# A change to a kernel

A Trainium2 kernel in Tile. Each change is traced through the code before it is run; then its result is given, and at the end why.

## The inputs

From the reference program:

~~~python
D_MODEL = 2048
BATCH = 1
SEQ = 256
DEPTH = 1
MIX_WIDTH = D_MODEL
ATTN_WIDTH = MIX_WIDTH // 2
SSM_WIDTH = MIX_WIDTH - ATTN_WIDTH
HEAD_DIM = 64
N_Q_HEADS = ATTN_WIDTH // HEAD_DIM
KV_RATIO = 8
N_KV_HEADS = N_Q_HEADS // KV_RATIO
KV_DIM = N_KV_HEADS * HEAD_DIM
WINDOW = 128
SSM_GROUP = 16
N_SSM_GROUPS = SSM_WIDTH // SSM_GROUP
STATE = 64
IN_COLS = ATTN_WIDTH + 2 * KV_DIM + SSM_WIDTH
D_FF = ((8 * D_MODEL // 3 + 255) // 256) * 256
CONV_WIDTH = 3
EPS = 1e-6
NEG = -1e30
kernel_name = "hybrid_swa_s5_convffn_sandwich_adaln"
_drawn_inputs = setup_inputs
def setup_inputs(seed: int = 0) -> dict:
    key = jax.random.key(seed)
    ks = jax.random.split(key, 32)
    nrm = jax.random.normal
    G, P, H = N_SSM_GROUPS, STATE, SSM_GROUP
    return {
        "x": nrm(ks[0], (BATCH, SEQ, D_MODEL), jnp.float32),
        "c": nrm(ks[1], (BATCH, D_MODEL), jnp.float32),
        "w_ada": nrm(ks[2], (DEPTH, D_MODEL, 6 * D_MODEL), jnp.float32) * (0.5 * D_MODEL ** -0.5),
        "b_ada": nrm(ks[3], (DEPTH, 6 * D_MODEL), jnp.float32) * 0.02,
        "g_pre_mix": 1.0 + 0.1 * nrm(ks[4], (DEPTH, D_MODEL), jnp.float32),
        "g_post_mix": 1.0 + 0.1 * nrm(ks[5], (DEPTH, D_MODEL), jnp.float32),
        "w_in": nrm(ks[6], (DEPTH, D_MODEL, IN_COLS), jnp.float32) * D_MODEL ** -0.5,
        "attn_sinks": nrm(ks[7], (DEPTH, N_Q_HEADS), jnp.float32),
        "lam_re": -0.5 + 0.01 * nrm(ks[8], (DEPTH, G, P), jnp.float32),
        "lam_im": jnp.pi * jnp.arange(P, dtype=jnp.float32)[None, None, :]
                  + 0.01 * nrm(ks[9], (DEPTH, G, P), jnp.float32),
        "log_step": jax.random.uniform(ks[10], (DEPTH, G), jnp.float32,
                                       minval=math.log(1e-3), maxval=math.log(1e-1)),
        "ssm_b_re": nrm(ks[11], (DEPTH, G, P, H), jnp.float32) * (2 * H) ** -0.5,
        "ssm_b_im": nrm(ks[12], (DEPTH, G, P, H), jnp.float32) * (2 * H) ** -0.5,
        "ssm_c_re": nrm(ks[13], (DEPTH, G, H, P), jnp.float32) * 0.5,
        "ssm_c_im": nrm(ks[14], (DEPTH, G, H, P), jnp.float32) * 0.5,
        "ssm_d": nrm(ks[15], (DEPTH, G, H), jnp.float32),
        "w_glu": nrm(ks[16], (DEPTH, SSM_WIDTH, SSM_WIDTH), jnp.float32) * SSM_WIDTH ** -0.5,
        "g_attn_out": 1.0 + 0.1 * nrm(ks[17], (DEPTH, ATTN_WIDTH), jnp.float32),
        "g_ssm_out": 1.0 + 0.1 * nrm(ks[18], (DEPTH, SSM_WIDTH), jnp.float32),
        "w_out": nrm(ks[19], (DEPTH, MIX_WIDTH, D_MODEL), jnp.float32) * MIX_WIDTH ** -0.5,
        "g_pre_ffn": 1.0 + 0.1 * nrm(ks[20], (DEPTH, D_MODEL), jnp.float32),
        "g_post_ffn": 1.0 + 0.1 * nrm(ks[21], (DEPTH, D_MODEL), jnp.float32),
        "w_up": nrm(ks[22], (DEPTH, D_MODEL, 2 * D_FF), jnp.float32) * D_MODEL ** -0.5,
        "conv_w": nrm(ks[23], (DEPTH, CONV_WIDTH, 2 * D_FF), jnp.float32) * CONV_WIDTH ** -0.5,
        "conv_b": nrm(ks[24], (DEPTH, 2 * D_FF), jnp.float32) * 0.01,
        "w_down": nrm(ks[25], (DEPTH, D_FF, D_MODEL), jnp.float32) * D_FF ** -0.5,
    }
def setup_inputs(seed=0):
    import zlib
    import numpy as np
    out = dict(_drawn_inputs(seed))
    spreads = {}
    factors = {'attn_sinks': 3.227, 'lam_re': 8.0, 'conv_b': 7.389}
    for name, (base, spread) in spreads.items():
        noise = np.random.default_rng([zlib.crc32(name.encode()), seed]).standard_normal(out[name].shape)
        drawn = base * np.exp(spread * noise) if base else spread * noise
        out[name] = __import__('jax').numpy.asarray(drawn.astype(out[name].dtype))
    for name, factor in factors.items():
        out[name] = (out[name] * factor).astype(out[name].dtype)
    return out
~~~

## The kernel

This version passes the check below. Parts that the changes do not touch are left out, as marked.

~~~python
import math
from contextlib import ExitStack
import concourse.bass as bass
import concourse.tile as tile
from concourse import mybir
from concourse._compat import with_exitstack
F32 = mybir.dt.float32
F32R = mybir.dt.float32r
AF = mybir.ActivationFunctionType
ALU = mybir.AluOpType
AX = mybir.AxisListType
PSUM = bass.MemoryType.PSUM
DRAM = bass.MemoryType.DRAM
P = 128
D = 2048
KD = D // P
S = 256
FF = 5632
KF = FF // P
HD = 64
T = 8
NC = S // T
NQ = 32
SH = 16
EPS = 1e-6
NEG = -1e30
LATE = 11
DV = (2, 3)
MAGIC = 12582912.0
TWO_PI = 2.0 * math.pi
TP1 = 6.28125
# ... lines 32 to 42 stand in the diff
               ("g_attn", 8), ("g_ssm", 8), ("sinks", 16), ("lam_re", 32), ("lam_im", 32), ("log_step", 32)):
    C1[_n] = (_off, _w)
    _off += _w
C1W = _off
C1A = C1["lam_re"][0]
def dap(ap, offset, dims):
    return bass.AP(tensor=ap.tensor, offset=ap.offset + offset, ap=[list(d) for d in dims])
@with_exitstack
def decoder_layer(ctx: ExitStack, tc: tile.TileContext, i, out):
    nc = tc.nc
    ctx.enter_context(tc.manual_schedule(engines={mybir.EngineType.SP}))
    V, A, G, PE = nc.vector, nc.scalar, nc.gpsimd, nc.tensor
# ... lines 55 to 67 left out
    const = ctx.enter_context(tc.tile_pool(name="const", bufs=1, reuse_waits="tile"))
    rawp = ctx.enter_context(tc.tile_pool(name="rawp", bufs=6, reuse_waits="tile"))
    keep = ctx.enter_context(tc.tile_pool(name="keep", bufs=1, reuse_waits="tile"))
    dram = ctx.enter_context(tc.tile_pool(name="dram", bufs=1, space=DRAM))
    psum = ctx.enter_context(tc.tile_pool(name="psum", bufs=1, space=PSUM))
    def bank(b, name):
        return psum.tile([P, 512], F32, tag=f"b{b}", name=name)
    cnt = [0]
    def raw(src, cols, name, q=None):
        cnt[0] += 1
        t = rawp.tile([P, 2048], F32, tag="raw", name=f"{name}_{cnt[0]}")
        (q or nc.sync).dma_start(t[:, :cols], src)
        return t
    c1 = const.tile([P, C1A], F32, name="c1")
    nc.sync.dma_start(c1, i["consts"][:, :C1A])
    def col(name):
        o_, w_ = C1[name]
        return c1[:, o_:o_ + w_]
    ident = col("ident")
# ... lines 87 to 92 left out
    stat = const.tile([P, 64], F32, name="stat")
    neg_half = const.tile([P, 2], F32, name="neg_half")
    V.memset(neg_half, -0.5)
    ones = const.tile([P, 32], F32, name="ones")
    V.memset(ones, 1.0)
    sel = const.tile([P, 1], F32, name="sel")
    V.reduce_sum(sel, ident[:, ::32], axis=AX.X)
    csil = const.tile([P, KD], F32, name="csil")
    A.activation(csil, col("cT"), AF.Exp, scale=-1.0)
    V.tensor_scalar_add(csil, csil, 1.0)
    V.reciprocal(csil, csil)
    V.tensor_mul(csil, csil, col("cT"))
    s0 = ExitStack()
    s0.enter_context(tc.manual_schedule(engines={mybir.EngineType.Pool}))
# ... lines 107 to 113 stand in the diff
    bp1 = const.tile([P, 6 * KD], F32, name="bp1")
# ... lines 115 to 128 stand in the diff
    def rstd_of(dst, sums, width, n):
        V.tensor_scalar(dst, sums, 1.0 / n, EPS, ALU.mult, ALU.add)
        G.tensor_tensor(dst, dst, neg_half[:, :width], ALU.pow)
    def act_scale(dst, src, s_):
        A.activation(dst, src, AF.Copy, scale=s_)
    act = ctx.enter_context(tc.tile_pool(name="act", bufs=1, reuse_waits="tile"))
    s1 = ExitStack()
    s1p = ExitStack()
    p1 = s1.enter_context(tc.tile_pool(name="p1", bufs=1, reuse_waits="tile"))
    p2b = s1.enter_context(tc.tile_pool(name="p2b", bufs=1, reuse_waits="tile"))
    p2 = s1p.enter_context(tc.tile_pool(name="p2", bufs=1, reuse_waits="tile", side="right"))
    hT = [act.tile([P, 8, S], F32, tag=f"A{j}", name=f"hT{j}") for j in range(2)]
    xsq = p1.tile([P, 2, D], F32, tag="Z0", name="xsq")
    czd = p2.tile([P, 2048], F32, tag="X", name="czd")
    rbc = czd[:, 1664:1664 + S]
    for tt in range(2):
        V.tensor_tensor_reduce(xsq[:, tt], x0[:, tt], x0[:, tt], 1.0, 0.0, ALU.mult, ALU.add, accum_out=stat[:, tt:tt + 1])
    t1 = p1.tile([P, 4096], F32, tag="Z1", name="t1")
# ... lines 147 to 160 left out
    G.tensor_tensor(edt, e_col, log_dt, ALU.pow)
    rstd_of(stat[:, 2:4], stat[:, 0:2], 2, D)
    for tt in range(2):
        for k in range(0, KD, 4):
            ps = bank(4 + (k // 4) % 2, "ps_xt")
            for kk in range(4):
                PE.transpose(ps[:, kk * P:(kk + 1) * P], x0[:, tt, (k + kk) * P:(k + kk + 1) * P], ident)
            A.copy(hT[k // 8][:, k % 8:k % 8 + 4, tt * P:(tt + 1) * P], ps.rearrange("p (a b) -> p a b", a=4))
    def norm_rows(dst, r, ps):
        for tt in range(2):
            diag = xsq[:, 0, tt * P:(tt + 1) * P]
# ... lines 172 to 183 stand in the diff
    ld_win(0)
    ld_ada(1)
    b_in = tmp1(2, NQ, SH)
    nc.sync.dma_start(b_in, i["ssm_b"])
    b_re, b_im = b_in[:, 0], b_in[:, 1]
    mag, ang, nn, rr, ab, sn, cs = (tmp1(NQ) for _ in range(7))
    dt = edt
    V.tensor_mul(mag, lr, dt)
    G.tensor_tensor(mag, e_col, mag, ALU.pow)
# ... lines 193 to 204 left out
    A.activation(cs, ab, AF.Sin, scale=-1.0, bias=half_pi)
# ... lines 206 to 225 left out
    den, t0, am1, fr, fi = (tmp1(NQ) for _ in range(5))
# ... lines 227 to 271 left out
        ps = bank(7, "ps_wt")
# ... lines 273 to 278 left out
    bd = p2b.tile([P, 2, NQ, 2 * SH], F32, tag="V", name="bd")
    G.memset(bd, 0.0)
    dd = p2.tile([P, 2, 3 * P], F32, tag="s", name="dd", bufs=2)[:, 0, :P].rearrange("p (a b) -> p a b", a=T)
    G.dma_start(dd, i["d_diag"])
    mask = p2.tile([P, 2 * P], F32, name="mask")
    G.dma_start(mask, i["mask"])
    c_in = czd[:, 0:1024].rearrange("p (a b c) -> p a b c", a=2, b=NQ)
    ztmp = czd[:, 1152:1664].rearrange("p (a b c) -> p a b c", a=QN, b=T)
    ld_win(1)
    nc.sync.dma_start(c_in, i["ssm_c"])
    Z = []
    def z_chunk(qc, e=G, ztmp=ztmp):
        if qc == 0:
            Z.extend(p1.tile([P, NQ, T, SH], F32, tag=f"Z{r}", name=f"Z{r}") for r in range(2))
        qs = slice(qc * QN, (qc + 1) * QN)
        pr, pi, pn = (pw[r][:, qs, :T] for r in range(3))
# ... lines 295 to 302 stand in the diff
    def ld_winb(k4):
        wb[k4] = raw(i["w_in_b"][k4], 2048, "winb")
    def proj_a(k, cts):
        hk = hT[k // 8][:, k % 8]
# ... lines 307 to 341 stand in the diff
        for k in range(-1, KD):
            n = k + 1
            if n == 2:
                sv = ExitStack()
                sv.enter_context(tc.manual_schedule(engines={mybir.EngineType.DVE}))
            turn = W_AT.index(k) if k in W_AT else None
            if 1 < n < KD:
# ... lines 349 to 363 stand in the diff
                    w_turn(turn, 0)
                proj_a(k, range(8, 11))
                if turn is not None:
                    w_turn(turn, 1)
                proj_a(k, range(11, 14))
            if n == 2:
                sc_re, sc_im, sc_t = a8[0][:, :, 0], a8[1][:, :, 1], a8[1][:, :, 0]
                G.tensor_copy(sc_re[:, :, 0], pw[0][:, :, T])
                G.tensor_copy(sc_im[:, :, 0], pw[1][:, :, T])
                for m in (1, 2, 4):
                    t = sc_t[:, :, :m]
                    sr = sc_re[:, :, m - 1:m].to_broadcast([P, NQ, m])
                    si = sc_im[:, :, m - 1:m].to_broadcast([P, NQ, m])
# ... lines 377 to 380 left out
                    G.tensor_sub(orr, orr, t)
                    G.tensor_mul(oi, zr, si)
                    G.tensor_mul(t, zi, sr)
                    G.tensor_add(oi, oi, t)
                G.tensor_copy(a8[0][:, :, 1], sc_re)
                G.tensor_scalar_mul(a8[1][:, :, 0], sc_im, -1.0)
            if n in W_AT:
                w_chunk(W_AT.index(n), V)
            if n == W_AT[-1] + 1:
                for g2 in range(2):
                    A.copy(bd[g2 * HD:(g2 + 1) * HD, :, :, g2 * SH:(g2 + 1) * SH], bb[g2 * HD:(g2 + 1) * HD])
                kd = p1.tile([P, P, T], F32, tag="bb", name="kd")
                ztmp2 = kd[:, :P // 2].rearrange("p (a b c) d -> p a b (c d)", a=QN, b=T)
            if n in Z_AT:
                z_chunk(Z_AT.index(n), V, ztmp2)
# ... lines 396 to 404 stand in the diff
        row = dram.tile(list(src.shape), F32, name=f"row_{cnt[0]}")
        nc.gpsimd.dma_start(row, src)
        return row
# ... lines 408 to 414 stand in the diff
    def proj_held(acc, held, tt, n):
        tk = slice(tt * P, (tt + 1) * P)
        half, n2 = n // 2, n % 2
        for _, kk, nk, hi, lo, wh, wl, of in held:
            if of == half:
                for a_, b_, last in ((hi, wh, False), (hi, wl, False), (lo, wh, True)):
                    PE.matmul(acc[tt * 4 + n], lhsT=a_[:, tk], rhs=b_[:, n2 * 512:(n2 + 1) * 512],
                              start=False, stop=(kk == nk - 1 and last))
    def proj_tokens(acc, kk, nk, hi, lo, wh, wl, half, tts=(0, 1)):
        for tt in tts:
            tk = slice(tt * P, (tt + 1) * P)
            for a_, b_, first, last in ((hi, wh, True, False), (hi, wl, False, False), (lo, wh, False, True)):
                for n2 in range(2):
                    PE.matmul(acc[tt * 4 + half * 2 + n2], lhsT=a_[:, tk], rhs=b_[:, n2 * 512:(n2 + 1) * 512],
                              start=(kk == 0 and first), stop=(kk == nk - 1 and last))
    s1m = ExitStack()
    s1m.enter_context(tc.manual_schedule(engines={mybir.EngineType.PE}))
# ... lines 432 to 446 stand in the diff
        pairs.append((ps[:, 2 * P:2 * P + 2], part, vec * KD + m))
    def cols():
        res, part, o = pairs.pop(0)
        ada_cols(part, 2, res)
        A.copy(ada[:, o:o + 2], res)
    accB = []
    def mm_winb(k4, kk):
        if k4 + kk == 0:
            accB.extend(bank(b, f"accB{b}") for b in (5, 6))
        wt = wb[k4]
        k = 4 * k4 + kk
        for ct in range(4):
            PE.matmul(accB[ct // 2][:, (ct % 2) * S:(ct % 2 + 1) * S], lhsT=wt[:, kk * 512 + ct * P:kk * 512 + (ct + 1) * P],
                      rhs=hT[k // 8][:, k % 8], start=(k == 0 and ct % 2 == 0), stop=(k == KD - 1), skip_group_check=True)
    uT = act.tile([P, 2, T, 4, NC], F32, tag="B0", name="uT")
    ud = dram.tile([2, T, SH, 8, 4 * NC], F32, name="ud")
    U = act.tile([P, 2, 8, 4, NC], F32, tag="B1", name="U")
    for b in range(4):
        m4 = 2 * b % 4
        (A.copy if b % 2 == 0 else V.tensor_copy)(
            uT[:, b // 2, ::-1, m4:m4 + 2].rearrange("p j m c -> p m j c"), accA[b].rearrange("p (m c j) -> p m j c", m=2, j=T))
# ... lines 468 to 471 left out
    kT = p2.tile([P, S], F32, name="kT")
    vT = p2.tile([P, 3 * P], F32, tag="pT", name="vT", bufs=2)[:, :S]
    A.copy(kT, accA[4][:, :S])
    A.copy(vT, accA[4][:, S:])
    qT = p2.tile([P, 8, S], F32, tag="X", name="qT")
    def q_tiles(b, e):
        e(qT[:, 2 * b:2 * b + 2].rearrange("p a b -> p (a b)"), (accA[5], accA[6], *accB)[b])
    q_tiles(0, V.tensor_copy)
# ... lines 480 to 493 stand in the diff
            for r in range(2):
                for q4 in range(4):
                    q = (half * 4 + q8) * 4 + q4
                    PE.matmul(ps[q4 * 32:(q4 + 1) * 32, q8 * P:(q8 + 1) * P], lhsT=bd[:, r, q],
                              rhs=Z[r][:, q].rearrange("p a b -> p (a b)"), start=(r == 0), stop=(r == 1),
# ... lines 499 to 511 stand in the diff
    def v_bank(vb):
        ps = bank((2, 3, 4, 7)[vb], "ps_v")
        for b4 in range(4):
            for q4 in range(4):
                q, g2 = vb * 8 + (b4 // 2) * 4 + q4, b4 % 2
                PE.matmul(ps[32 * q4:32 * q4 + 32, b4 * P:(b4 + 1) * P], lhsT=u_of(2 * q + g2),
                          rhs=W[:, q, :, g2 * HD:(g2 + 1) * HD], start=True, stop=True, tile_position=(0, 32 * q4),
                          skip_group_check=True)
        V.tensor_copy(vt(vb).rearrange("p (q r) (g s) -> p q r g s", q=2, g=2),
                      ps.rearrange("p (q g r s) -> p q r g s", q=2, g=2, r=2))
    def v_turn(vb):
        if vb == 0:
            Vs.append(p2b.tile([P, NQ, 2, NC], F32, tag="V", name="Vs"))
        ps = bank((2, 3, 4, 7)[vb], "ps_vtr")
# ... lines 526 to 532 left out
    def scan(n):
        XB = Vs[0].rearrange("p q r (b i) -> p q r b i", b=NB)
        for st in range(steps[0], steps[0] + n):
            if st < NI - 1:
                i_ = st + 1
                s1_, s2_ = st1[:, :, :, :NB], st2[:, :, :, :NB]
                V.tensor_mul(s1_, XB[:, :, :, :, i_ - 1], a8[0][:, :, :, :1].to_broadcast([P, NQ, 2, NB]))
                V.tensor_mul(s2_, XB[:, :, ::-1, :, i_ - 1], a8[1][:, :, :, :1].to_broadcast([P, NQ, 2, NB]))
                V.tensor_add(s1_, s1_, XB[:, :, :, :, i_])
                V.tensor_add(XB[:, :, :, :, i_], s1_, s2_)
            else:
                b_ = st - NI + 2
                c_ = XB[:, :, :, b_ - 1, NI - 1:NI]
                V.tensor_mul(st1, a8[0], c_.to_broadcast([P, NQ, 2, NI]))
                V.tensor_mul(st2, a8[1], c_[:, :, ::-1].to_broadcast([P, NQ, 2, NI]))
                V.tensor_add(st1, st1, st2)
                V.tensor_add(XB[:, :, :, b_], XB[:, :, :, b_], st1)
        steps[0] += n
    X2 = []
    CH = NC // 2
    def x2_half(ch):
        if ch == 0:
            X2.extend(act.tile([P, NQ // 2, 2, 2, NC], F32, tag=t, name=f"X2{t}") for t in ("A0", "B0"))
            for half in range(2):
                G.memset(X2[half], 0.0)
        c0 = max(ch * CH, 1)
        for half in range(2):
            for g2 in range(2):
                rows = slice(g2 * HD, (g2 + 1) * HD)
                (V.tensor_copy if ch and g2 else A.copy)(
                    X2[half][rows, :, :, g2, c0:(ch + 1) * CH],
                    Vs[0][rows, half * 16:half * 16 + 16, :, c0 - 1:(ch + 1) * CH - 1])
    M = []
    def toeplitz():
# ... lines 567 to 573 stand in the diff
        pss[hp] = [bank(((0, 1), (5, 6))[hp > 3 and hp % 2][h2], "ps_s") for h2 in range(2)]
        for qs, ks, os_ in ((slice(0, P), slice(0, P), slice(0, P)), (slice(P, S), slice(0, S), slice(P, 3 * P))):
            for h2 in range(2):
                rows = slice(h2 * HD, (h2 + 1) * HD)
                PE.matmul(pss[hp][h2][:, os_], lhsT=qT[rows, hp, qs], rhs=kT[rows, ks], start=True, stop=True,
                          tile_position=(h2 * HD, 0), skip_group_check=True)
    def att_max(hp):
        if hp > 1 and hp % 3 == 2:
            s_ = prob[hp] = p1.tile([P, 2, 3 * P], F32, tag="bb", name="s_")
        else:
            s_ = prob[hp] = p2.tile([P, 2, 3 * P], F32, tag="s", name="s_", bufs=2)
        st = ast[:, hp]
        for h2 in range(2):
            sink = col("sinks")[:, hp + 8 * h2:hp + 8 * h2 + 1]
            for b, bs in ((0, slice(0, P)), (1, slice(P, 3 * P))):
# ... lines 589 to 595 left out
    def att_norm(hp):
        st, s_ = ast[:, hp], prob[hp]
        V.tensor_add(st[:, :, 2:4], st[:, :, 2:4], st[:, :, 4:6])
        V.reciprocal(st[:, :, 2:4], st[:, :, 2:4])
        for h2 in range(2):
            for b, bs in ((0, slice(0, P)), (1, slice(P, 3 * P))):
                V.tensor_scalar_mul(s_[:, h2, bs], s_[:, h2, bs], st[:, h2, 2 + b:3 + b])
    def pv(hp, heads=(0, 1)):
        s_ = prob[hp]
        pT = pts.setdefault(hp, [])
        for h2 in heads:
            psp = bank((4, 3 if hp < 4 else 4 if hp < 6 else 6)[h2], "ps_p")
            for b in range(3):
                PE.transpose(psp[:, b * P:(b + 1) * P], s_[:, h2, b * P:(b + 1) * P], ident)
            pT.append(p2.tile([P, 3 * P], F32, tag="pT", name="pT", bufs=2))
            A.copy(pT[h2], psp[:, :3 * P])
    def att_out(hp):
        pT = pts.pop(hp)
        o = bank(7, "ps_o")
        for tk, kt, pb, first, last in ((slice(0, P), 0, 0, True, True), (slice(P, S), 0, 1, True, False),
                                        (slice(P, S), 1, 2, False, True)):
            for h2 in range(2):
                rows = slice(h2 * HD, (h2 + 1) * HD)
                PE.matmul(o[rows, tk], lhsT=vtok[:, kt, rows], rhs=pT[h2][:, pb * P:(pb + 1) * P], start=first, stop=last,
                          tile_position=(0, h2 * HD), skip_group_check=True)
        A.copy(qT[:, hp], o[:, :S])
    zys = []
    psy = {}
    def y_mu(yb, n4s=range(4)):
        if yb not in psy:
            psy[yb] = bank((2, 3)[yb % 2], "ps_y")
        for n4 in n4s:
            for g4 in range(4):
                g = 4 * (yb * 4 + n4) + g4
                PE.matmul(psy[yb][32 * g4:32 * g4 + 32, n4 * P:(n4 + 1) * P], lhsT=u_of(g), rhs=M[0][:, g % 8, :, g // 8], start=(n4 == 0),
                          stop=False, tile_position=(0, 32 * g4), skip_group_check=True)
    def y_cx(yb, n4s=range(4)):
        if yb == 0 and n4s[0] == 0:
            zys.append(p2b.tile([P, 2, T, 8, SH], F32, tag="V", name="zy"))
        ps = psy[yb]
        for n4 in n4s:
            n = yb * 4 + n4
            cs_ = slice(n4 * P, (n4 + 1) * P)
            for r in range(2):
                for q2 in range(2):
                    q = 2 * n + q2
                    PE.matmul(ps[HD * q2:HD * q2 + HD, cs_], lhsT=X2[q // 16][:, q % 16, r].rearrange("p a b -> p (a b)"),
                              rhs=Z[r][:, q].rearrange("p a b -> p (a b)"), start=False, stop=(r == 1),
                              tile_position=(0, HD * q2), skip_group_check=True)
    def y_block(yb, n4s=range(4)):
        y_mu(yb, n4s)
        y_cx(yb, n4s)
    def y_out(yb):
        ps = psy.pop(yb)
        n8 = (yb % 2) * 4
        V.tensor_copy(zys[0][:, yb // 2, :, n8:n8 + 4].rearrange("p j n h -> p n j h"),
                      ps.rearrange("p (n j h) -> p n j h", n=4, j=T))
    zTs = []
    def z_part(n):
        if n == 0:
            zTs.append(act.tile([P, 2, 4, NC, T], F32, tag="A1", name="zT"))
        zT = zTs[0]
        ps = bank(n % 2, "ps_z")
        for jj in range(4):
# ... lines 660 to 668 stand in the diff
            third.append(p2.tile([P, 2, 3 * P], F32, tag="s", name="s_sq", bufs=2).rearrange("p a b -> p (a b)"))
        sq_sum, scr = third[0][:, :S], third[0][:, S:2 * S]
        if m == 0:
            G.tensor_mul(sq_sum, qT[:, m], qT[:, m])
        else:
            G.tensor_mul(scr, qT[:, m], qT[:, m])
            G.tensor_add(sq_sum, sq_sum, scr)
    mh = [None, None]
    ml = [None, None]
    def sum_rows(ps, sq, m=0, first=None, last=None):
        first = m == 0 if first is None else first
        last = m == 7 if last is None else last
        for tt in range(2):
            PE.matmul(ps[:, tt:tt + 1], lhsT=sq[:, tt * P:(tt + 1) * P], rhs=ones[:, :1], start=(first and tt == 0),
                      stop=last, skip_group_check=True)
    def att_highs(m0, m1):
        if m0 == 0:
            mh[0] = [pz.tile([P, S], F32R, tag=f"mh{m}", name="mh0") for m in range(8)]
        for m in range(m0, m1):
            A.activation(mh[0][m], qT[:, m], AF.Copy, scale=col("g_attn")[:, m:m + 1])
    def att_lows(m0, m1):
        if m0 == 0:
            ml[0] = act.tile([P, 8, S], F32R, tag="A0", name="ml0")
        for m in range(m0, m1):
            V.scalar_tensor_tensor(ml[0][:, m], qT[:, m], col("g_attn")[:, m:m + 1], mh[0][m].bitcast(F32), ALU.mult,
                                   ALU.subtract)
    def B(k4, *kks):
        for kk in kks:
# ... lines 697 to 709 stand in the diff
    pv(0)
    B(0, 2)
# ... lines 712 to 802 stand in the diff
    att_out(4)
    att_norm(6)
# ... lines 805 to 821 stand in the diff
    s2 = ExitStack()
    hilo = ctx.enter_context(tc.tile_pool(name="hilo", bufs=5, reuse_waits="tile"))
    hilox = s2.enter_context(tc.tile_pool(name="hilox", bufs=3, reuse_waits="tile"))
    pz = s2.enter_context(tc.tile_pool(name="pz", bufs=1, reuse_waits="tile"))
    nhl = [0]
    def hl(src, name, last=False, e="av"):
# ... lines 828 to 831 left out
        split(h, l, src, e)
        return h, l
    outs_, out_w = [], {}
    def ld_out():
        outs_.append(raw(i["w_out"][len(outs_)], 2048, "wout"))
    def out_hl(n):
        out_w[n // 2, n % 2] = hl(outs_[n // 2][:, (n % 2) * 1024:(n % 2 + 1) * 1024], "wout")
    ssm = act.tile([P, 8, S], F32, tag="B1", name="ssm")
    nrm = const.tile([P, 4, 2], F32, name="nrm")
    psg = {}
    def glu_mm(ct, ks=range(8)):
        if ct not in psg:
            psg[ct] = bank((0, 4, 2, 3)[ct % 4], "ps_g")
# ... lines 845 to 852 stand in the diff
    att_out(6)
    glu_mm(1)
    att_out(7)
    psq = bank(7, "psq_s")
    sqs = {}
    for ct in range(8):
        if ct > 1:
# ... lines 860 to 867 stand in the diff
        if ct in (0, 1, 3, 4):
            do()
        sqs[ct] = pz.tile([P, S], F32, tag="sq0" if ct == 0 else "sq", name="sqs", bufs=1 if ct == 0 else 2)
        for m in {0: (0, 1, 2), 1: (3, 4, 5), 2: (6, 7)}.get(ct, ()):
            att_square(m)
        if ct < 4:
            att_highs(2 * ct, 2 * ct + 2)
            att_lows(2 * ct, 2 * ct + 2)
        if ct == 4:
            psq_a = bank(1, "psq_a")
# ... lines 878 to 882 left out
        A.activation(sqs[ct], ssm[:, ct], AF.Square)
        if 0 < ct < 7:
            G.tensor_add(sqs[0], sqs[0], sqs[ct])
        for n in ((0,), (1, 2), (3,))[ct - 5] if ct > 4 else ():
            out_hl(n)
    p3 = s2.enter_context(tc.tile_pool(name="p3", bufs=1, reuse_waits="tile"))
    TAIL = 3
    acc = [bank(b, f"mix{b}") for b in range(6)]
    held = []
# ... lines 892 to 908 left out
    for tt in range(2):
        diags.append(p3.tile([P, P], F32, tag="diag", name="diag", bufs=2))
        V.tensor_scalar_mul(diags[tt], ident, nrm[:, 3, tt:tt + 1])
    out_proj(2, 0)
    ps = bank(6, "r_ssm")
# ... lines 914 to 923 left out
    def ssm_half(m):
        for mm in (m, m + 1):
            V.scalar_tensor_tensor(ssm[:, mm], ssm[:, mm], col("g_ssm")[:, mm:mm + 1], r_ssm, ALU.mult, ALU.mult)
            mh[1].append(pz.tile([P, S], F32R, tag=f"mh{mm}", name="mh1"))
            split(mh[1][mm], ml[1][:, mm], ssm[:, mm])
    G1 = None
    nw = 9
    for k in range(3, KD):
        while len(outs_) < min(k + 3, KD):
            ld_out()
            if late_ada:
                ld()
        while nw < min(2 * k + 6, 2 * KD):
            out_hl(nw)
            nw += 1
        out_proj(k, 0)
        out_proj(k, 1)
        if 3 < k < 8:
# ... lines 942 to 948 stand in the diff
            V.tensor_add(g1c, ada[:, GT_M * KD:(GT_M + 1) * KD], bp1[:, GT_M * KD:(GT_M + 1) * KD])
            V.tensor_mul(g1c, g1c, col("g_post_mix"))
            G1 = []
        elif G1 is not None and len(G1) == 0 and k > 6:
            G1 = [dram.tile([P, KD], F32, name="g1_row")]
            nc.sync.dma_start(G1[0], g1c)
        elif G1 is not None and len(G1) == 1:
            G1.append(p3.tile([P, D], F32, name="G1"))
            nc.sync.dma_start(G1[1], dap(G1[0], 0, [[0, P], [1, D]]))
    G1 = G1[1]
    ld(len(late_ada))
    while ada_in:
        do()
    V.tensor_add(scale[:, 1], ada[:, SC_F * KD:(SC_F + 1) * KD], bp1[:, SC_F * KD:(SC_F + 1) * KD])
    V.tensor_mul(scale[:, 1], scale[:, 1], col("g_pre_ffn"))
# ... lines 964 to 978 left out
    def add_bank(tt, n, prod, dst, o):
        sl = slice(n * 512, (n + 1) * 512)
        V.scalar_tensor_tensor(dst[:, tt, sl], prod[:, sl], stat[:, o + 5:o + 6], x1[:, tt, sl], ALU.mult, ALU.add)
    def finish_rows(pool, tt, acc, Gr, dst, o, eps, store):
        cnt[0] += 1
        prod = rawp.tile([P, D], F32, tag="raw", name=f"prod_{cnt[0]}")
# ... lines 985 to 990 left out
        for n in range(4):
            if n < DV[tt]:
                add_bank(tt, n, prod, dst, o)
            else:
                sl = slice(n * 512, (n + 1) * 512)
# ... lines 996 to 1001 left out
    prods = [rawp.tile([P, D], F32, tag="raw", name=f"prod{tt}") for tt in range(2)]
# ... lines 1003 to 1005 left out
        for kk in range(4):
# ... lines 1007 to 1016 left out
    def up_mm(f, vg, parts):
        ps = bank((2 * f + vg) % 6, "ps_u")
        for half in range(2):
            wh, wl = parts[half]
            for k in range(8):
                kk, ks = half * 8 + k, slice(k * P, (k + 1) * P)
# ... lines 1023 to 1088 left out
    ps = bank(6, "ps_rn")
# ... lines 1090 to 1094 left out
    p4 = ctx.enter_context(tc.tile_pool(name="p4", bufs=1, reuse_waits="tile"))
    rbc = p4.tile([P, S], F32, name="rbc")
    A.copy(rbc, ps[:, :S])
    s1m.close()
    V, A, G = free
# ... lines 1100 to 1108 left out
    def up_tile(f, vg, y):
        n_ = 2 * f + vg + 2
        if 2 < n_ < 2 * KF:
            ups.append(hl_up(n_ // 2, n_ % 2))
        ps = up_mm(f, vg, ups.pop(0)) if f else early[vg]
        u = p4.tile([P, S], F32, tag=f"y{vg}", name="u", bufs=3)
        A.copy(u, ps[:, S:])
        V.tensor_add(u, u, ps[:, :S])
        if f < LATE:
            V.tensor_mul(u, u, rbc)
        w_ = cw[:, vg, f]
        A.activation(y, u[:, :S], AF.Identity, scale=w_[:, 2:3], bias=w_[:, 3:4])
        V.scalar_tensor_tensor(y[:, 1:], u[:, :S - 1], w_[:, 1:2], y[:, 1:], ALU.mult, ALU.add)
        V.scalar_tensor_tensor(y[:, 2:], u[:, :S - 2], w_[:, 0:1], y[:, 2:], ALU.mult, ALU.add)
    def norm_h2(m):
        t = ffa[:, LATE + m]
        h, l = h2_of(m)
        V.tensor_add(t, h.bitcast(F32), l.bitcast(F32))
# ... lines 1127 to 1133 stand in the diff
    def shift_cols(part, res, m):
        ada_cols(part, 2, res)
        o = SH_F * KD + m
        V.tensor_add(shift[:, 1, m:m + 2], res, col("bT")[:, o:o + 2])
    def add_shift():
        for m in range(KD):
            h, l = h2_of(m)
            t, s_ = ffa[:, LATE + m], shift[:, 1, m:m + 1]
            A.activation(h, t, AF.Identity, bias=s_)
            V.scalar_tensor_tensor(l, t, s_, h.bitcast(F32), ALU.add, ALU.subtract)
    def late_sum(n):
        f, vg = LATE - 1 - n // 2, n % 2
        t = raw(i["w_up_t"][f, vg], 2048, "wupt")
        V.tensor_tensor_reduce(t, t, shbc[0], 1.0, 0.0, ALU.mult, ALU.add, accum_out=rlate[:, vg, f:f + 1])
# ... lines 1148 to 1155 left out
    for f in range(KF):
        if f == LATE:
            add_shift()
        for vg in range(2):
# ... lines 1160 to 1167 left out
            if n < 2 * LATE:
# ... lines 1169 to 1172 left out
                elif n < KD:
                    shift_cols(*shp)
                    if n == KD - 1:
# ... lines 1176 to 1179 left out
                        shbc.append(row_bcast(to_row(shr), keep.tile([P, D], F32, tag="cbc", name="shbc")))
# ... lines 1181 to 1189 left out
    held = []
# ... lines 1191 to 1199 left out
            G2 = row_bcast(to_row(g2c), act.tile([P, D], F32, tag="A0", name="G2"))
# ... lines 1201 to 1215 left out
def _layout(x, c, w_ada, b_ada, g_pre_mix, g_post_mix, w_in, attn_sinks, lam_re, lam_im, log_step, ssm_b_re, ssm_b_im,
# ... lines 1217 to 1221 left out
    def cols(v):
        return v.reshape(-1, P).T
    def rows(v):
        return v.reshape(P, KD)
    def state(v):
        return v.reshape(NQ, 2, HD).transpose(1, 2, 0).reshape(P, NQ)
    pair = np.concatenate([np.concatenate([np.arange(HD) + h * HD for h in (m, m + 8)]) for m in range(8)])
    feat = np.arange(1024).reshape(8, 8, SH).transpose(0, 2, 1).reshape(-1)
    zfeat = (np.arange(2)[:, None, None, None] * 32 + np.arange(4)[None, :, None, None]
             + np.arange(8)[None, None, :, None] * 4) * SH + np.arange(SH)
    zfeat = zfeat.reshape(-1)
    parts = {
        "cT": c[0].reshape(P, KD), "ident": np.eye(P, dtype=f32),
        "bT": np.concatenate([(rows if v in (GT_M, GT_F) else cols)(b_ada[0][v * D:(v + 1) * D]) for v in range(6)], axis=1),
        "g_pre_mix": cols(g_pre_mix[0]),
        "g_pre_ffn": cols(g_pre_ffn[0]), "g_post_mix": rows(g_post_mix[0]), "g_post_ffn": rows(g_post_ffn[0]), "g_attn": cols(g_attn_out[0][pair]),
        "g_ssm": cols(g_ssm_out[0][zfeat]), "sinks": np.broadcast_to(attn_sinks[0][None], (P, 16)),
        "lam_re": state(lam_re[0]), "lam_im": state(lam_im[0]),
        "log_step": state(np.broadcast_to(log_step[0][:, None], (64, HD))),
# ... lines 1241 to 1252 stand in the diff
    a["w_in_a"] = np.concatenate([wu, wk, wv, wq[:, :512]], axis=1).reshape(KD, P, 1792)
    def state4(v):
        return v.reshape(NQ, 2, HD, SH).transpose(1, 2, 0, 3).reshape(P, 1, NQ, SH)
    a["ssm_b"] = np.concatenate([state4(v) for v in (ssm_b_re[0], ssm_b_im[0])], axis=1)
    a["ssm_c"] = np.concatenate([state4(v.transpose(0, 2, 1)) for v in (ssm_c_re[0], ssm_c_im[0])], axis=1)
    d = np.zeros((64, SH, SH), f32)
    d[:, np.arange(SH), np.arange(SH)] = ssm_d[0]
    a["d_diag"] = d.reshape(T, P, SH).transpose(1, 0, 2)
    a["w_in_b"] = wq[:, 512:].reshape(4, 4, P, 512).transpose(0, 2, 1, 3).reshape(4, P, 2048)
    qi, kj = np.arange(P)[:, None], np.arange(P)[None, :]
    own, prev = np.where(kj <= qi, 0.0, NEG), np.where(kj > qi, 0.0, NEG)
    a["mask"] = np.concatenate([prev, own], axis=1).astype(f32)
    wg = w_glu[0][zfeat][:, zfeat]
    a["w_glu"] = wg.reshape(8, P, 4, 2, P).transpose(2, 1, 3, 0, 4).reshape(4, P, 2048)
# ... lines 1267 to 1288 left out
~~~

## The check

Each version is built for the chip and then run in the instruction-level simulator with its race detector on. The run must end, and the outputs must be finite and agree with the reference within bounds. A version can fail by a data race, a semaphore race, a deadlock, NaN or inf, wrong values, a read of memory that it has not written, or a refusal by the build. The simulator fills memory that was never written with NaN and refuses most reads of bytes that still belong to an earlier tile. Tile gives a tile its slot at its first write; tiles of one tag take their slots in the order in which the code first writes them, while other ready work may be reordered; a deadlock over slots is found when the kernel is built.

## Change 1, to the kernel above

~~~diff
--- before.py
+++ after.py
@@ -32,11 +32,9 @@
 TP2 = 0.0019350051879882812
 TP3 = TWO_PI - TP1 - TP2
 SH_M, SC_M, GT_M, SH_F, SC_F, GT_F = range(6)
-PAIRS = [((SC_M, m), (SH_M, m)) for m in range(KD)]
-PAIRS += [((v, m), (v, m + 1)) for v, n in ((GT_M, KD), (SC_F, 4), (SH_F, KD)) for m in range(0, n, 2)]
-PAIR = {p: n for n, p in enumerate(PAIRS)}
-SINGLES = [(v, m) for v in (SC_F, GT_F) for m in range(KD) if not any((v, m) in p for p in PAIRS)]
-SINGLE = {g: n for n, g in enumerate(SINGLES)}
+W_AT = (2, 3, 4, 5, 6, 7, 8, 9)
+Z_AT = (10, 11, 12, 13, 14)
+ON_PE = {(v, m) for v, n in ((SH_M, KD), (GT_M, 10), (SH_F, KD)) for m in range(n)} | {(SC_M, m) for m in (0, 1, *Z_AT)}
 C1 = {}
 _off = 0
 for _n, _w in (("cT", 16), ("ident", 128), ("bT", 96), ("g_pre_mix", 16), ("g_pre_ffn", 16), ("g_post_mix", 16), ("g_post_ffn", 16),
@@ -107,7 +105,7 @@
     after = []
     ada = const.tile([P, 6 * KD], F32, name="ada")
     def ada_granule(vec, m, cbc):
-        return ada_sum(vec, m, raw(i["w_ada"][SINGLE[vec, m]], 2048, f"ada{vec}"), cbc)
+        return ada_sum(vec, m, raw(i["w_ada"][vec, m], 2048, f"ada{vec}"), cbc)
     def ada_sum(vec, m, t, cbc):
         dst = ada[:, vec * KD + m:vec * KD + m + 1]
         return nc.vector.tensor_tensor_reduce(t, t, cbc, 1.0, 0.0, ALU.mult, ALU.add, accum_out=dst)
@@ -115,14 +113,13 @@
     V.tensor_scalar_add(bp1, col("bT"), 1.0)
     shift = const.tile([P, 2, KD], F32, name="shift")
     scale = const.tile([P, 2, KD], F32, name="scale")
-    def ld_pair(*p):
-        return [raw(i["w_adap"][PAIR[p], hh], 2048, f"ada{p[0][0]}") for hh in range(2)]
     def ada_mm(ts, ps):
-        for kc in range(KD):
-            j = kc % 4
-            PE.matmul(ps[32 * j:32 * j + 32, :2 * P], lhsT=csil[:, kc:kc + 1].to_broadcast([P, 32]),
-                      rhs=ts[kc // 8][:, kc % 8 * 2 * P:(kc % 8 + 1) * 2 * P], start=(kc < 4), stop=(kc >= KD - 4),
-                      tile_position=(0, 32 * j), skip_group_check=True)
+        for v, t in enumerate(ts):
+            for kc in range(KD):
+                j = kc % 4
+                PE.matmul(ps[32 * j:32 * j + 32, v * P:(v + 1) * P], lhsT=csil[:, kc:kc + 1].to_broadcast([P, 32]),
+                          rhs=t[:, kc * P:(kc + 1) * P], start=(kc < 4), stop=(kc >= KD - 4), tile_position=(0, 32 * j),
+                          skip_group_check=True)
     def ada_cols(part, n, dst):
         for v in range(n):
             PE.matmul(dst[:, v:v + 1], lhsT=part[:, v * P:(v + 1) * P], rhs=sel, start=True, stop=True, skip_group_check=True)
@@ -172,12 +169,23 @@
             V.tensor_scalar_mul(diag, ident, r[:, tt:tt + 1])
             PE.matmul(ps[:, tt * P:(tt + 1) * P], lhsT=ones[:, :1].to_broadcast([P, P]), rhs=diag, start=True, stop=True)
         A.copy(dst, ps[:, :S])
-    norm_rows(rbc, stat[:, 2:4], bank(7, "ps_rn"))
+    norm_rows(rbc, stat[:, 2:4], bank(6, "ps_rn"))
+    x_place = keep.tile([P, 2, D], F32, tag="x", name="x_place")
+    kdz = x_place[:, 0]
+    cbc = [x_place[:, 1]]
+    cdiag = xsq[:, 1]
+    for kc in range(KD):
+        A.activation(cdiag[:, kc * P:(kc + 1) * P], ident, AF.Copy, scale=csil[:, kc:kc + 1])
+    def c_part(n):
+        ps, sl = bank(7, "ps_c"), slice(n * 512, (n + 1) * 512)
+        PE.matmul(ps, lhsT=ones[:, :1].to_broadcast([P, P]), rhs=cdiag[:, sl], start=True, stop=True)
+        A.copy(cbc[0][:, sl], ps)
     KZ = (T - 1) * SH * T
-    kdd = dram.tile([P, KZ + P * T], F32, name="kdd")
-    adaA, winA = {}, {}
+    md = dram.tile([T, P, P * T], F32, name="md")
+    scA, shA, winA = {}, {}, {}
     def ld_ada(k):
-        adaA[k] = ld_pair((SC_M, k), (SH_M, k))
+        scA[k] = raw(i["w_ada"][SC_M, k], 2048, "scm")
+        shA[k] = raw(i["w_ada"][SH_M, k], 2048, "shm")
     def ld_win(k):
         winA[k] = raw(i["w_in_a"][k], 1792, "win")
     ld_ada(0)
@@ -295,8 +303,6 @@
         cr_, ci_ = c_in[:, 0, qs], c_in[:, 1, qs]
         cmul(Z[0][:, qs], bp(pr), bp(pi), bm(cr_), bm(ci_), ALU.subtract, ztmp, e)
         cmul(Z[1][:, qs], bp(pn), bp(pr), bm(cr_), bm(ci_), ALU.subtract, ztmp, e)
-    W_AT = (2, 3, 4, 5, 6, 7, 8, 9)
-    Z_AT = (10, 11, 12, 13, 14)
     Z_AT_G = (10, 11, 12)
     accA = [bank(b, f"accA{b}") for b in range(7)]
     wb = {}
@@ -307,35 +313,52 @@
         for ct in cts:
             PE.matmul(accA[ct // 2][:, (ct % 2) * S:(ct % 2 + 1) * S], lhsT=winA[k][:, ct * P:(ct + 1) * P], rhs=hk,
                       start=(k == 0 and ct % 2 == 0), stop=(k == KD - 1), skip_group_check=True)
-    late_ada = [g for g in SINGLES if g[0] == SC_F]
-    late_pairs = [p for p in PAIRS if p[0][0] == GT_M or p[0] in ((SC_F, 0), (SC_F, 2))]
+    late_ada = [(v, m) for v in (GT_M, SC_F) for m in range(KD) if (v, m) not in ON_PE]
+    late_pairs = [(GT_M, m) for m in range(KD) if (GT_M, m) in ON_PE]
     ada_in, pair_in = [], []
     def ld(n=1):
         for vec, m in late_ada[:n]:
-            ada_in.append((vec, m, raw(i["w_ada"][SINGLE[vec, m]], 2048, f"ada{vec}")))
+            ada_in.append((vec, m, raw(i["w_ada"][vec, m], 2048, f"ada{vec}")))
         del late_ada[:n]
     def ldp():
-        p = late_pairs.pop(0)
-        pair_in.append((p[0], ld_pair(*p)))
+        for vec, m in late_pairs[:2]:
+            pair_in.append((vec, m, raw(i["w_ada"][vec, m], 2048, f"ada{vec}")))
+        del late_pairs[:2]
     scn = keep.tile([P, D], F32, tag="cbc", name="scn")
     a8 = [scn[:, r * 512:(r + 1) * 512].rearrange("p (q r i) -> p q r i", q=NQ, r=2) for r in range(2)]
     adap = {}
+    loads = "w p d w p w p d w p d d p d d d d d d g g g g d d d d".split()
+    def pump(n=1):
+        for what in loads[:n]:
+            {"w": lambda: ld_winb(len(wb)), "p": ldp, "d": ld, "g": ld_glu}[what]()
+        del loads[:n]
+    wg_ = []
+    def ld_glu():
+        wg_.append(raw(i["w_glu"][len(wg_)], 2048, "wglu"))
     def ada_part(n):
         ps = bank(7, "ps_ada")
-        ada_mm(adaA.pop(n), ps)
-        part = p2.tile([P, 3 * P], F32, tag="pT", name="part", bufs=2)[:, :2 * P]
+        sc, sh = scA.pop(n), shA.pop(n)
+        if (SC_M, n) in ON_PE:
+            ts = [sh, sc]
+        else:
+            ts = [sh]
+            ada_sum(SC_M, n, sc, cbc[0])
+        ada_mm(ts, ps)
+        w = len(ts) * P
+        part = p2.tile([P, 3 * P], F32, tag="pT", name="part", bufs=2)[:, :w]
         with tc.high_priority():
-            A.copy(part, ps[:, :2 * P])
-        adap[n] = ps, part
+            A.copy(part, ps[:, :w])
+        adap[n] = ps, part, len(ts)
     def h_col(n):
-        ps, part = adap.pop(n)
-        res = ps[:, 2 * P:2 * P + 2]
-        ada_cols(part, 2, res)
+        ps, part, nt = adap.pop(n)
+        res = ps[:, 2 * P:2 * P + nt]
+        ada_cols(part, nt, res)
         with tc.high_priority():
             hk = hT[n // 8][:, n % 8]
-            V.tensor_scalar(scale[:, 0, n:n + 1], res[:, 0:1], bp1[:, SC_M * KD + n:SC_M * KD + n + 1],
+            sc = res[:, 1:2] if nt > 1 else ada[:, SC_M * KD + n:SC_M * KD + n + 1]
+            V.tensor_scalar(scale[:, 0, n:n + 1], sc, bp1[:, SC_M * KD + n:SC_M * KD + n + 1],
                             col("g_pre_mix")[:, n:n + 1], ALU.add, ALU.mult)
-            V.tensor_add(shift[:, 0, n:n + 1], res[:, 1:2], col("bT")[:, SH_M * KD + n:SH_M * KD + n + 1])
+            V.tensor_add(shift[:, 0, n:n + 1], res[:, 0:1], col("bT")[:, SH_M * KD + n:SH_M * KD + n + 1])
             V.scalar_tensor_tensor(hk, hk, scale[:, 0, n:n + 1], rbc, ALU.mult, ALU.mult)
             A.activation(hk, hk, AF.Identity, bias=shift[:, 0, n:n + 1])
     with tc.manual_schedule(engines={mybir.EngineType.PE}):
@@ -349,15 +372,24 @@
                 ld_ada(n)
                 ld_win(n)
             if k == 0:
-                proj_a(k, range(9))
+                c_part(0)
+                proj_a(k, range(5))
+                c_part(1)
+                proj_a(k, range(5, 9))
+            elif k == 1:
+                c_part(3)
+                proj_a(k, range(2))
             if n < KD:
                 ada_part(n)
             if k > 0:
-                proj_a(k, range(5))
+                proj_a(k, range(2 if k == 1 else 0, 5))
             elif k == 0:
-                proj_a(k, range(9, 14))
+                proj_a(k, range(9, 13))
             if n < KD:
                 h_col(n)
+            if k == 0:
+                c_part(2)
+                proj_a(k, range(13, 14))
             if k > 0:
                 proj_a(k, range(5, 8))
                 if turn is not None:
@@ -396,9 +428,7 @@
             if n in Z_AT_G:
                 z_chunk(len(Z_AT) + Z_AT_G.index(n))
             if n == KD - 1:
-                ld_winb(0)
-                ldp()
-                ld_winb(1)
+                pump(5)
         sv.close()
     def to_row(src):
         cnt[0] += 1
@@ -408,7 +438,7 @@
     def row_bcast(row, dst):
         nc.gpsimd.dma_start(dst, dap(row, 0, [[0, P], [1, D]]))
         return dst
-    c_row = to_row(csil)
+    c_row = to_row(cbc[0][:1, :])
     def split(hi, lo, src, e="av"):
         (A.copy if e[0] == "a" else V.tensor_copy)(hi, src)
         (V if e[1] == "v" else G).tensor_sub(lo, src, hi.bitcast(F32))
@@ -432,15 +462,16 @@
     free = V, A, G
     V, A, G = (in_order(e) for e in free)
     after.extend((V, A, G))
-    cbc = []
     def do():
+        pump()
         after[0].no_earlier(ada_sum(*ada_in.pop(0), cbc[0]))
     parts = const.tile([P, 3, 2 * P], F32, tag="pw", name="parts")
     pairs, npair = [], [0]
     def pair():
-        (vec, m), ts = pair_in.pop(0)
+        pump()
+        (vec, m, t0), (_, _, t1) = pair_in.pop(0), pair_in.pop(0)
         ps = bank(7, "ps_ada")
-        ada_mm(ts, ps)
+        ada_mm((t0, t1), ps)
         part = parts[:, npair[0] % 3]
         npair[0] += 1
         A.copy(part, ps[:, :2 * P])
@@ -480,14 +511,12 @@
     q_tiles(1, A.copy)
     for half in range(2):
         nc.sync.dma_start(U[:, half].rearrange("p g m c -> p g (m c)"), ud[half].rearrange("j h g x -> (j h) g x"))
-    ldp()
     vtok = p2.tile([P, 2, P], F32, name="vtok")
     def v_tok():
         ps = bank(4, "ps_vt")
         for tt in range(2):
             PE.transpose(ps[:, tt * P:(tt + 1) * P], vT[:, tt * P:(tt + 1) * P], ident)
         A.copy(vtok.rearrange("p a b -> p (a b)"), ps[:, :2 * P])
-    kdz = []
     def k_half(half):
         ps = bank((7, 0)[half], "ps_k")
         for q8 in range(4):
@@ -499,13 +528,13 @@
                               tile_position=(0, 32 * q4), skip_group_check=True)
         hs = slice(half * 4, half * 4 + 4)
         if half == 0:
-            kdz.append(keep.tile([P, 2, D], F32, tag="x", name="kdz")[:, 0])
-            G.memset(kdz[0][:, :KZ], 0.0)
-        kk = kdz[0][:, KZ:KZ + P * T].rearrange("p (x o) -> p x o", o=T)
+            G.memset(kdz[:, :KZ], 0.0)
+        kk = kdz[:, KZ:KZ + P * T].rearrange("p (x o) -> p x o", o=T)
         A.copy(kk[:, :, hs].rearrange("p x o -> p o x"), ps.rearrange("p (o x) -> p o x", o=4))
         V.tensor_add(kk[:, :SH, hs], kk[:, :SH, hs], dd[:, hs].rearrange("p o x -> p x o"))
         if half:
-            nc.gpsimd.dma_start(kdd, kdz[0][:, :KZ + P * T])
+            for n in range(T):
+                nc.gpsimd.dma_start(md[n], kdz[:, n * SH * T:n * SH * T + P * T])
     Vs = []
     def vt(vb):
         return W[:, vb * 8:vb * 8 + 2].rearrange("p a b c -> p (a b) c")
@@ -567,7 +596,7 @@
         M.append(p1.tile([P, 8, P, 8], F32, tag="WM", name="M"))
         for g in range(8):
             nc.gpsimd.dma_start(M[0][:, g].rearrange("p x o -> p (x o)"),
-                                dap(kdd, g * SH * (KZ + P * T), [[SH * T, T], [KZ + P * T, SH], [1, P * T]]))
+                                dap(md, g * SH * P * T, [[P * P * T, T], [P * T, SH], [1, P * T]]))
     ast = p2.tile([P, 8, 2, 6], F32, name="ast")
     pss, prob, pts = {}, {}, {}
     def att_scores(hp):
@@ -660,9 +689,6 @@
             PE.transpose(ps[:, jj * P:(jj + 1) * P], zys[0][:, n // 2, (n % 2) * 4 + jj].rearrange("p a b -> p (a b)"), ident)
         A.activation(zT[:, n // 2, :, :, (n % 2) * 4:(n % 2) * 4 + 4].rearrange("p a c j -> p (a c) j"),
                      ps.rearrange("p (j m) -> p m j", j=4), AF.Gelu_apprx_tanh)
-    wg_ = []
-    def ld_glu():
-        wg_.append(raw(i["w_glu"][len(wg_)], 2048, "wglu"))
     third = []
     def att_square(m):
         if m == 0:
@@ -697,13 +723,14 @@
             mm_winb(k4, kk)
     k_half(0)
     att_scores(0)
+    B(0, 0)
+    pair()
     att_max(0)
-    B(0, 0)
     k_half(1)
     v_tok()
-    pair()
     B(0, 1)
     cols()
+    do()
     att_norm(0)
     for vb in range(4):
         v_bank(vb)
@@ -712,91 +739,82 @@
     for vb in range(4):
         v_turn(vb)
     toeplitz()
-    ld_winb(2)
     att_scores(1)
     att_max(1)
+    B(0, 3)
+    pump()
+    scan(2)
     pair()
-    B(0, 3)
-    scan(2)
+    att_out(0)
+    B(1, 0)
     cols()
-    ldp()
-    B(1, 0)
-    att_out(0)
     att_norm(1)
     scan(2)
     pv(1)
     att_scores(2)
     B(1, 1, 2)
-    ldp()
     att_max(2)
     scan(2)
-    pair()
     B(1, 3)
-    cols()
-    ld_winb(3)
-    B(2, 0)
+    pump()
     att_out(1)
     att_norm(2)
     scan(2)
-    B(2, 1)
+    B(2, 0)
     pv(2)
     att_scores(3)
-    ldp()
+    B(2, 1)
+    pair()
     att_max(3)
     scan(2)
-    pair()
     B(2, 2)
     cols()
+    att_out(2)
     B(2, 3)
-    att_out(2)
+    pump()
     att_norm(3)
     x2_half(0)
     x2_half(1)
-    cbc.append(row_bcast(c_row, keep.tile([P, D], F32, tag="cbc", name="cbc")))
-    ldp()
+    do()
+    pv(3)
+    y_mu(0)
+    B(3, 0)
     pair()
-    B(3, 0)
+    do()
+    B(3, 1)
     cols()
-    pv(3)
-    B(3, 1)
-    pair()
-    ldp()
+    y_mu(1)
     B(3, 2)
-    cols()
-    y_mu(0)
     att_out(3)
+    do()
     B(3, 3)
-    ldp()
-    pair()
-    q_tiles(2, A.copy)
-    q_tiles(3, V.tensor_copy)
+    pump()
     y_cx(0)
     y_out(0)
-    cols()
-    y_mu(1)
-    att_scores(4)
+    q_tiles(2, A.copy)
+    q_tiles(3, A.copy)
+    do()
     y_cx(1)
     y_out(1)
+    att_scores(4)
     att_scores(5)
+    pair()
     att_max(4)
-    ldp()
-    pair()
+    do()
     y_block(2, (0, 1))
+    cols()
     att_max(5)
-    cols()
     att_scores(6)
     att_norm(4)
     pv(4, (0,))
+    do()
     y_block(2, (2, 3))
     y_out(2)
     pv(4, (1,))
     att_norm(5)
-    ldp()
-    ld_glu()
-    pair()
+    do()
     z_part(0)
     y_block(3, (0, 1))
-    cols()
     att_max(6)
     att_scores(7)
     pv(5, (0,))
@@ -805,17 +823,14 @@
     z_part(1)
     y_block(3, (2, 3))
     y_out(3)
-    ld_glu()
+    do()
     att_max(7)
     pv(5, (1,))
-    pair()
-    ld_glu()
-    ld()
     zf = zTs[0].rearrange("p n m c j -> p (n m) (c j)")
     z_part(2)
-    cols()
+    att_norm(7)
+    do()
     z_part(3)
-    att_norm(7)
     pv(6)
     att_out(5)
     s1.close()
@@ -845,8 +860,6 @@
         for k in ks:
             PE.matmul(psg[ct][:, :S], lhsT=wg_[ct // 2][:, (ct % 2 * 8 + k) * P:(ct % 2 * 8 + k + 1) * P], rhs=zf[:, k],
                       start=(k == 0), stop=(k == 7))
-    ld_glu()
-    ld()
     glu_mm(0, range(4))
     pv(7)
     glu_mm(0, range(4, 8))
@@ -860,8 +873,6 @@
             glu_mm(ct)
         if ct in (1, 3, 5, 6, 7):
             ld_out()
-        if ct in (1, 3):
-            ld()
         sg = pz.tile([P, S], F32, tag="sg", name="sg", bufs=2)
         A.activation(sg, psg.pop(ct)[:, :S], AF.Sigmoid)
         V.tensor_mul(ssm[:, ct], sg, zf[:, ct])
@@ -942,7 +953,7 @@
             ssm_half(2 * k - 8)
         if ada_in:
             do()
-        if k == 5:
+        if k == 11:
             x1 = ld_x("x1")
         if G1 is None:
             g1c = p3.tile([P, KD], F32, name="g1c")
@@ -1127,7 +1138,7 @@
         V.tensor_mul(t, t, rbc)
     def shift_pair(m):
         ps = bank(7, "ps_ada")
-        ada_mm(ld_pair((SH_F, m), (SH_F, m + 1)), ps)
+        ada_mm([raw(i["w_ada"][SH_F, m + v], 2048, "ada") for v in range(2)], ps)
         part = parts[:, m // 2 % 3]
         A.copy(part, ps[:, :2 * P])
         return part, ps[:, 2 * P:2 * P + 2], m
@@ -1241,12 +1252,13 @@
     }
     a["consts"] = np.concatenate([parts[n] for n in C1], axis=1)
     a["x"] = x[0].reshape(2, P, D).transpose(1, 0, 2)
-    def granule(v, m):
-        w = w_ada[0][:, v * D:(v + 1) * D]
-        return w[:, m::KD] if v in (GT_M, GT_F) else w[:, m * P:(m + 1) * P]
-    a["w_adap"] = np.array([np.concatenate([granule(*g).reshape(P, KD, P) for g in p], axis=2).reshape(P, 2, D).transpose(1, 0, 2)
-                            for p in PAIRS])
-    a["w_ada"] = np.array([granule(*g).T for g in SINGLES])
+    ga = []
+    for v in range(6):
+        for m in range(KD):
+            w = w_ada[0][:, v * D:(v + 1) * D]
+            w = (w[:, m::KD] if v in (GT_M, GT_F) else w[:, m * P:(m + 1) * P]).reshape(P, KD, P)
+            ga.append((w if (v, m) in ON_PE else w.transpose(2, 1, 0)).reshape(P, D))
+    a["w_ada"] = np.array(ga).reshape(6, KD, P, D)
     w = w_in[0]
     wq, wk, wv, wu = w[:, :1024][:, pair], w[:, 1024:1152], w[:, 1152:1280], w[:, 1280:]
     wu = wu[:, feat]
~~~

### Trace

1. Hunks, in order.
- `PAIRS`/`SINGLES` become `W_AT`, `Z_AT`, `ON_PE`.
- `w_ada` is indexed `[vec, m]`; `ada_mm` takes one [P, 2048] tile per vector.
- `norm_rows` moves to bank 6. New `x_place` (keep, tag "x") holds `kdz` and `cbc[0]`; `cdiag` lies in `xsq[:, 1]`; `c_part` uses bank 7; DRAM `md` replaces `kdd`.
- `late_ada`/`late_pairs` are rebuilt; `loads` and `pump` order the tag "raw" loads; `ada_part` and `h_col` take one or two vectors.
- The projection loop gains `c_part` and splits `proj_a`.
- `pump(5)` comes at n = 15. `c_row` is taken from `cbc[0][:1]`.
- `do` and `pair` call `pump`.
- `k_half` writes T copies to `md`; `toeplitz` reads them.
- The main sequence is reordered over banks 0 to 7.
- Loads leave the glu part, `x1` moves to k == 11, `shift_pair` and `_layout` follow the new weight layout.

2. Does the weight order agree with the broadcast? `cT` is `c[0].reshape(P, KD)`, so d = 16p + kc. `cdiag[:, kc * P + p]` is nonzero only on row p, with `csil[p, kc]`; the ones matmul puts that at `cbc[kc * P + p]`. The non-PE layout is `w.transpose(2, 1, 0)`, giving column kc*P + p. The PE layout leaves [p, kc*P + col], and `ada_mm` reads `t[:, kc * P:(kc + 1) * P]`. Both agree. `c_row` carries the same order as the transposed granules, GT_F among them. Its consumers are in lines left out.

3. Is `cbc[0]` fully written before a read? `c_part(0)`, `(1)` and `(2)` run at k = 0, and `c_part(3)` at k = 1 before `ada_part(2)`. The first `ada_sum` on it is n = 2, since `(SC_M, 0)` and `(SC_M, 1)` are in `ON_PE`. All 4 × 512 columns are there.

4. Bank 7 in that loop: `ada_part(n)` opens it and `h_col(n)` ends it. At k = 0 the order is c_part(0), c_part(1), ada_part(1), h_col(1), c_part(2). At k = 1 it is c_part(3), ada_part(2), h_col(2). No `c_part` lies inside an open pair. `proj_a` ranges at k = 0 are 0–5, 5–9, 9–13, 13; at k = 1 they are 0–2, 2–5, 5–8, 8–11, 11–14. Fourteen tiles each, with the even `ct` of every bank first at k = 0, so the start flag comes before its odd partner. `norm_rows` finishes with bank 6 ahead of `accA[6]`.

5. `md`: `md[n]` gets `kdz[:, n*128 : n*128 + 1024]`; the last ends at 896 + 1024 = 1920, within 2048. The read strides `[P * P * T, T], [P * T, SH]` yield `kdz[g*16 + h, j*128 + x]`, as `kdd` did.

6. Are the lists ever empty at a pop? `late_ada` has 6 + 16 = 22 entries, `late_pairs` 10, which is 5 `p`. `loads` has 4 w, 5 p, 14 d, 4 g. `pump(5)` gives w0 p0 d0 w1 p1. pair 1 pumps w2 and pops p0. do 1 pumps p2 and pops d0. A bare pump gives d1. pair 2 pumps w3 and pops p1. A bare pump gives p3, pair 3 pumps d2 and pops p2, a bare pump gives d3, do 2 pumps p4 and pops d1. pair 4 pops p3 and pair 5 pops p4. Ten `do` calls precede the glu loop and four are in it, matching 14 d. No pop fails.

7. `pump(5)` asks for 7 "raw" tiles against `bufs=6`, with the U loads behind the seventh on SP. The seventh needs a slot; pair 1 frees p0's two. On PE, pair 1 follows `k_half(0)`, `att_scores(0)` and `B(0, 0)`, which name bd, Z, qT, kT, hT and `wb[0]`, never U. No cycle shows there.

8. `x1` shares tag "x" with `x_place`. With five `ld_out` before the k loop, k = 3 to 10 load the remaining 8 granules and consume them; the `do()` comes before `ld_x("x1")` at k = 11. Lines 892 to 908 are left out, so the number of `outs_` at entry is not fully printed.

9. Bank 7 in the main sequence. `pair()` does `ps = bank(7, "ps_ada")`, writes it, and stores `ps[:, 2 * P:2 * P + 2]`. `cols()` later writes that slice by `ada_cols` and reads it by `A.copy(ada[:, o:o + 2], res)`. So the tile is live from `pair` to `cols`. Which calls lie between?
- pair 1: `att_max(0)`, `k_half(1)` (bank 0), `v_tok` (bank 4), `B(0, 1)` (banks 5/6). Clean.
- pair 2: the new text is `pair()`, `att_out(0)`, `B(1, 0)`, `cols()`.
- pair 3: `att_max(3)`, `scan`, `B(2, 2)`. Clean.
- pair 4: `do()`, `B(3, 1)`. Clean.
- pair 5: `att_max(4)`, `do()`, `y_block(2, (0, 1))` on bank 2. Clean.

10. Does `att_out(0)` really take bank 7? It says `o = bank(7, "ps_o")`, and its first access is a PE matmul into `o[rows, tk]`. `bank` uses tag `b7` in a pool with `bufs=1`, so `o` gets its slot only after `ps_ada` of pair 2 is released. That release depends on every accessor, including the `ada_cols` matmuls of the following `cols()`. Could PE run those first? `s1m` holds a manual schedule for PE over this whole part and closes only after `rbc` is written, so the matmuls of `att_out(0)` stand ahead of those in `cols()`. The wait is circular: `att_out(0)` waits for the release, the release waits for `cols()`, `cols()` is behind `att_out(0)` on PE. The old order had `cols()` before `att_out(0)`, which avoided this.

11. Remaining places: the `B` calls cover (0,0) through (3,3) once each in order. `shift_pair` passes two tiles, both in `ON_PE`. `h_col` reads `res[:, 0:1]` as shift, matching `ts = [sh, sc]`. Nothing wrong shows there.

12. Weighing: layouts, broadcast and load counts hold. The cycle over tag `b7` between pair 2 and its `cols()` exists on every schedule, because PE is in program order, and it would be met while slots are allotted at build, before any value is computed. The forecast is a deadlock.

Verdict before the run: it deadlocks (chance of passing: 4 in 100).

### Result

The version deadlocked.

~~~text
DeadlockException: Deadlock detected!
Tile X2A0_1948 (needed by I-1950, InstMemset from kernel.py::58) is waiting for a slot of tag 'A0' of pool 'act' (bufs=1); all of that tag's slots are held by hT0_107.
Tile ps_o_1734 (needed by I-1735, InstMatmult from kernel.py::648) is waiting for a slot of tag 'b7' of pool 'psum' (bufs=1); all of that tag's slots are held by ps_ada_1700.
Tile ada2_62_1813 (needed by I-1814, InstDMACopy from kernel.py::77) is waiting for a slot of tag 'raw' of pool 'rawp' (bufs=6); all of that tag's slots are held by ada2_58_1533, ada2_59_1535, ada2_60_1688, winb_53_1336, winb_57_1431, winb_61_1698.
If the tiles on a line above must be live at the same time, raise bufs= for their tag or give some of them another tag.
  line 1297, in kernel: with tile.TileContext(nc, schedule_with_timeline_sim=True) as tc:
~~~

## Trying a fix

Step 10 found it: `ps_o_1734` is the `o` of `att_out(0)`, and `ps_ada_1700`, from pair 2, holds `b7`. The waits of `X2A0_1948` and `ada2_62_1813` follow, because the `B` matmuls behind it never free `hT0_107` or `winb_53_1336`. `att_out(0)` must follow `cols()`.

~~~diff
--- before.py
+++ after.py
@@ -746,7 +746,7 @@
     scan(2)
     pair()
-    att_out(0)
     B(1, 0)
     cols()
+    att_out(0)
     att_norm(1)
     scan(2)
~~~

Pair 2 now ends its use of bank 7 before `o` asks for it; no other printed `pair` to `cols` stretch takes that bank. `att_out(0)` still precedes `pv(1)`, which needs its two `pT` slots. `B(1, 3)` frees a "raw" slot for `ada2_62`, and pair 3 frees two more. The remaining risk is a hidden fault in the later "raw" order or in left-out lines around `x1`, so a pass is likely but not sure. Chance of passing: 77 in 100.

The patched version passed the check.

The run confirms that moving `att_out(0)` behind `cols()` cures the fault for the check; the patched version was not run on a chip. "`att_out(0)` must follow `cols()`" is too strong: by the code it could also stand ahead of `pair()`, which was not run. The patch gives up that call's place between pair 2 and `B(1, 0)`. The other hunks passed together; none was tested alone.

## Why change 1 failed

With one slot per PSUM tag, a tile that `pair()` leaves open must be closed by `cols()` before program order on the same engine reaches another first write to that tag. The single slot comes from `bufs=1` in the code and the message, the order from `manual_schedule` on PE. Before the change, `cols()` stood ahead of `att_out(0)`, so the bank was released in time.

On a chip. The build stops while the instructions are being ordered, so no program exists and nothing reaches a chip.

The trace in hindsight. Steps 9 and 10 decided it, and both hold: step 9 lists what lies between each `pair()` and `cols()`, and step 10 finds the cycle. The counts hold when recounted: ten `do()` calls before the glu loop and four in it against 14 `d`, five `p`, seven raw tiles in `pump(5)`, and 896 + 1024 = 1920. The deadlock message already bore out step 7: loads beyond the seventh tile, up to `winb_61`, got slots. Step 8 and the use of `c_row` in step 2 rest partly on lines left out; the pass of the patched version showed no fault in either.

To carry over. When a reordering moves a call between the halves of a split operation that keeps a tile open, list the tags that call takes. If it first writes a tile of the same tag on an engine whose program order also holds the closing half behind it, and no slot of that tag can come free before the closing half, the slots form a cycle. With `bufs=1` the open tile alone is enough.
